# A change to a kernel

A Trainium2 kernel in Tile for eight cores. Each change is traced through the code before it is run; then its result is given, and at the end why.

## The inputs

From the reference program:

~~~python
D_MODEL = 1024
BATCH = 1
SEQ = 512
DEPTH = 1
HEAD_DIM = 64
MEM_LEN = 256
GRID_W = 64
NA_HEADS = D_MODEL // (2 * HEAD_DIM)
NA_WIN_ROWS = 8
NA_WIN_COLS = 16
DIL_PAIRS = ((128, 1), (512, 4), (2048, 16))
DIL_GROUPS = len(DIL_PAIRS)
DIL_HEADS_PER_GROUP = D_MODEL // (4 * HEAD_DIM)
DIL_HEADS = DIL_GROUPS * DIL_HEADS_PER_GROUP
DIL_BLOCK = 128
MEM_HEADS = 4
T5_BUCKETS = 32
T5_MAX_DIST = 1024
N_GROUPS = 4
EXPERTS_PER_GROUP = 8
N_EXPERTS = N_GROUPS * EXPERTS_PER_GROUP
TOP_K = 2
D_EXPERT = D_MODEL // 2
MOE_BLOCK = 256
EPS = 1e-6
NEG_INF = -1e30
NA_W = NA_HEADS * HEAD_DIM
DIL_W = DIL_HEADS * HEAD_DIM
DIL_OUT_W = DIL_HEADS_PER_GROUP * HEAD_DIM
MEM_W = MEM_HEADS * HEAD_DIM
IN_COLS = 3 * NA_W + 3 * DIL_W + MEM_W
MIX_W = NA_W + DIL_OUT_W + MEM_W
IN_SPLITS = (NA_W, 2 * NA_W, 3 * NA_W, 3 * NA_W + DIL_W, 3 * NA_W + 2 * DIL_W, 3 * NA_W + 3 * DIL_W)
kernel_name = 'hybrid_natten_dilated_memory_hmoe_encoder'
_drawn_inputs = setup_float32
def setup_float32(seed: int = 0) -> dict:
    key = jax.random.key(0)
    ks = jax.random.split(key, 18)
    f32 = jnp.float32
    def nrm(k, shape, sc):
        return jax.random.normal(k, shape, f32) * sc
    L = DEPTH
    return {
        'x': nrm(ks[0], (BATCH, SEQ, D_MODEL), 1.0),
        'mem': nrm(ks[1], (BATCH, MEM_LEN, D_MODEL), 1.0),
        'g_mix': 1.0 + nrm(ks[2], (L, D_MODEL), 0.02),
        'w_in': nrm(ks[3], (L, D_MODEL, IN_COLS), D_MODEL ** -0.5),
        'qk_gain': 1.0 + nrm(ks[4], (L, 3, 2, HEAD_DIM), 0.02),
        'na_rpb': nrm(ks[5], (L, NA_HEADS, 2 * NA_WIN_ROWS - 1, 2 * NA_WIN_COLS - 1), 0.1),
        't5_table': nrm(ks[6], (T5_BUCKETS, DIL_HEADS), 0.1),
        'g_mem': 1.0 + nrm(ks[7], (L, D_MODEL), 0.02),
        'w_mem_kv': nrm(ks[8], (L, D_MODEL, 2 * MEM_W), D_MODEL ** -0.5),
        'w_out': nrm(ks[9], (L, MIX_W, D_MODEL), MIX_W ** -0.5),
        'g_ffn': 1.0 + nrm(ks[10], (L, D_MODEL), 0.02),
        'w_r1': nrm(ks[11], (L, D_MODEL, N_GROUPS), D_MODEL ** -0.5),
        'b_r1': nrm(ks[12], (L, N_GROUPS), 0.01),
        'w_r2': nrm(ks[13], (L, D_MODEL, N_EXPERTS), D_MODEL ** -0.5),
        'b_r2': nrm(ks[14], (L, N_EXPERTS), 0.01),
        'w1': nrm(ks[15], (L, N_EXPERTS, D_MODEL, D_EXPERT), D_MODEL ** -0.5),
        'w3': nrm(ks[16], (L, N_EXPERTS, D_MODEL, D_EXPERT), D_MODEL ** -0.5),
        'w2': nrm(ks[17], (L, N_EXPERTS, D_EXPERT, D_MODEL), D_EXPERT ** -0.5),
    }
def setup_float32(seed=0):
    import zlib
    import numpy as np
    out = dict(_drawn_inputs(seed))
    spreads = {}
    factors = {'g_mix': 3.76,
     'qk_gain': 4.464,
     'na_rpb': 2.933,
     't5_table': 3.163,
     'g_mem': 8.0,
     'b_r1': 23.648,
     'b_r2': 31.448,
     'g_ffn': 8.0}
    for name, (base, spread) in spreads.items():
        noise = np.random.default_rng([zlib.crc32(name.encode()), seed]).standard_normal(out[name].shape)
        drawn = base * np.exp(spread * noise) if base else spread * noise
        out[name] = jnp.asarray(drawn.astype(out[name].dtype))
    for name, factor in factors.items():
        out[name] = (out[name] * factor).astype(out[name].dtype)
    return out
def setup_inputs():
    return {k: jnp.asarray(v).astype(jnp.bfloat16) for k, v in setup_float32(0).items()}
~~~

## The kernel

This version passes the check below. Parts that the changes do not touch are left out, as marked.

~~~python
import math
import ml_dtypes
import numpy as np
from concourse import bass, mybir
F32 = mybir.dt.float32
BF = mybir.dt.bfloat16
F16 = mybir.dt.float16
I32 = mybir.dt.int32
SYNC = mybir.DependencyInfo(mybir.DependencyClass.Sync, mybir.DependencyReason.DATA)
AF = mybir.ActivationFunctionType
OP = mybir.AluOpType
AX = mybir.AxisListType
AP = bass.AP
EPS = 1e-6
NEG = -1e30
GROUPS = [list(range(8))]
ALL = ("core_a", "core_b", "hbm")
def input_shard_spec():
    return {
        "w1": (None, ALL, None, None),
        "w3": (None, ALL, None, None),
        "w2": (None, ALL, None, None),
    }
def t5_bucket(rel):
    rel = np.asarray(rel)
    n = np.abs(rel)
    upper = (rel > 0).astype(np.int64) * 16
    nf = np.maximum(n, 1).astype(np.float32)
    large = 8 + (np.log(nf / np.float32(8)) / np.float32(math.log(1024 / 8)) * np.float32(8)).astype(np.int64)
    return upper + np.where(n < 8, n, np.minimum(large, 15))
def bias_onehots():
    oh = np.zeros((2, 33, 8, 256), np.float32)
    n = np.arange(-127, 128)
    for s in range(2):
        deltas = [-1, 0, 1] + ([1, 2, 3] if s == 0 else [-3, -2, -1])
        vecs = [(4 * n + dl, 64, 1) for dl in deltas] + [(4 * n, 256, 4), (4 * n, 1024, 16)]
        for v, (d, half, dil) in enumerate(vecs):
            ok = (np.abs(d) <= half) & (d % dil == 0)
            b = t5_bucket(d)
            idx = np.where(ok, b, 32)
            oh[s, idx, v, np.arange(255)] = 1.0
    return oh.reshape(2, 33, 2048)
def na_masks():
    i = np.arange(128)
    cc = 15 - i % 16
    m = np.zeros((128, 3, 2, 4, 8, 4), np.float32)
    j = np.arange(16)
    def window(c, kc):
        c0 = np.clip(c - 8, 0, 48)
        return np.where((kc[None, :] >= c0[:, None]) & (kc[None, :] < c0[:, None] + 16), 0.0, NEG)
    edge = np.where(j < 8, 56 + j, j - 8)
    for v, (c, ka, kb) in enumerate(((cc, edge, 8 + j), (16 + cc, 8 + j, 24 + j), (48 + cc, 40 + j, edge))):
        m[:, v, 0] = window(c, ka).reshape(128, 4, 1, 4)
        m[:, v, 1] = window(c, kb).reshape(128, 4, 1, 4)
    return m.reshape(128, 768)
def consts():
    eye = np.eye(128, dtype=np.float32)
    tri = (np.arange(128)[:, None] <= np.arange(128)[None, :]).astype(np.float32)
    i = np.arange(128)
    permd, permn = np.zeros((128, 128), np.float32), np.zeros((128, 128), np.float32)
    permd[127 - ((i % 8) * 16 + (i // 8 - 2) % 16), i] = 1.0
    permn[(7 - i // 4 % 8) * 16 + 15 - (4 * (i // 32) + i % 4), i] = 1.0
    iota = np.broadcast_to(np.arange(1, 65, dtype=np.float32), (128, 64))
    return np.concatenate([eye, permd, permn, tri, np.ones((128, 128), np.float32), iota, na_masks()], axis=1)
def kernel(tc, ins, outs):
    nc = tc.nc
    V, S, T, G, Y = nc.vector, nc.scalar, nc.tensor, nc.gpsimd, nc.sync
    bf16 = ml_dtypes.bfloat16
    c16_d = nc.inline_tensor(consts().astype(bf16), name="c16")
    sel = np.zeros((128, 4, 64), np.float32)
    for a in range(4):
        sel[np.arange(128), a, 16 * a + np.arange(128) % 16] = 1.0
    sel_d = nc.inline_tensor(sel.reshape(128, 256).astype(bf16), name="sel16")
    eye_d = nc.inline_tensor(np.eye(128, dtype=np.float32), name="eye32")
    oh_d = nc.inline_tensor(bias_onehots().astype(bf16), name="t5oh")
    ms_d = nc.dram_tensor("ms_scratch", [512], F32)
    tv_d = nc.dram_tensor("t5_scratch", [8 * 256], BF)
    rp_d = nc.dram_tensor("rpb_scratch", [512], BF)
    pid = Y.partition_id()
    s_y, j_y = pid % 2, pid // 2
    pid_g = G.partition_id()
    s_g, j_g = pid_g % 2, pid_g // 2
    pid_a = S.partition_id()
    s_a = pid_a % 2
    pid_t = T.partition_id()
    s_t = pid_t % 2
    x_in, mem_in, w_in, wm_in = ins["x"][0], ins["mem"][0], ins["w_in"][0], ins["w_mem_kv"][0]
    import contextlib
    with contextlib.ExitStack() as es:
        P1 = es.enter_context(tc.sbuf_pool(name="persist", bufs=1))
        PS = es.enter_context(tc.psum_pool(name="psS", bufs=3))
        PT = es.enter_context(tc.psum_pool(name="psT", bufs=2))
        def ps_s(shape, dt=F32, name="sbank"):
            return PS.tile(shape, dt, name=name, tag="S")
        def ps_t(shape, dt=F32, name="tbank"):
            return PT.tile(shape, dt, name=name, tag="T")
        E1s = contextlib.ExitStack()
        E1 = E1s.enter_context(tc.sbuf_pool(name="early", bufs=1))
        W = E1s.enter_context(tc.sbuf_pool(name="work", bufs=2))
        R1s = contextlib.ExitStack()
        R1 = R1s.enter_context(tc.sbuf_pool(name="proj", bufs=1, side="right"))
        w1s = P1.tile([128, 4, 8, 512], BF, name="w1s")
        w3s = P1.tile([128, 4, 8, 512], BF, name="w3s")
        wo = P1.tile([128, 3, 4, 1024], BF, name="wo")
        with tc.manual_schedule(engines={mybir.EngineType.PE, mybir.EngineType.Activation, mybir.EngineType.DVE, mybir.EngineType.Pool, mybir.EngineType.SP}):
            wz = P1.tile([128, 512], BF, name="wz")
            V.memset(wz[:], 0.0)
            tiny = P1.tile([128, 1], F32, name="tiny")
            def warm(n, after=None):
                wp = ps_t([64, 512])
                for i in range(n):
                    m = T.matmul(wp[:], lhsT=wz[:, 0:64], rhs=wz[:], start=True, stop=True)
                    if i == 0 and after is not None:
                        tc.add_manual_dep(m.ins, after.ins.name, SYNC, reason="keeps the clock up")
            S.activation(out=tiny[:], in_=wz[:, 0:1], func=AF.Exp)
            warm(9)
            c16 = P1.tile([128, 1472], BF, name="c16")
            x = R1.tile([128, 4, 1024], BF, name="x")
            wd = R1.tile([128, 8, 10, 64], BF, name="wd")
            wn = R1.tile([128, 8, 3, 64], BF, name="wn")
            mm = R1.tile([128, 2, 1024], BF, name="mm")
            wm = R1.tile([128, 8, 2, 64], BF, name="wm")
            eye = P1.tile([128, 128], F32, name="eye")
            gx = P1.tile([128, 8], BF, name="gx")
            gm = P1.tile([128, 8], BF, name="gm")
            gf = P1.tile([128, 8], BF, name="gf")
            gains = P1.tile([128, 6], BF, name="gains")
            S.dma_start(out=c16[:, 0:128], in_=c16_d[:, 0:128])
            S.dma_start(out=gx[:], in_=ins["g_mix"][0].rearrange("(p k) -> p k", k=8))
            S.dma_start(out=gm[:], in_=ins["g_mem"][0].rearrange("(p k) -> p k", k=8))
            for c2 in range(2):
                for p0, nx, off in ((16, 14, 0), (0, 2, 56)):
                    Y.dma_start(
                        out=x[p0:p0 + 8 * nx, 2 * c2:2 * c2 + 2, :],
                        in_=AP(x_in.tensor, x_in.offset + (off + 2 * c2) * 1024, [[4096, nx], [65536, 8], [1024, 2], [1, 1024]]),
                    )
            w_pk = w_in.rearrange("(p k) c -> p k c", k=8)
            gsrc = ins["qk_gain"][0].rearrange("a b d -> d (a b)")
            for n, k in enumerate((0, 4, 1, 5, 2, 6, 3, 7)):
                Y.dma_start(out=wd[:, k], in_=AP(w_pk.tensor, w_pk.offset + 1536 + 64 * j_y + 4096 * k, [[8 * 4096, 128], [256, 10], [1, 64]]))
# ... lines 141 to 148 left out
            for h in range(2):
                Y.dma_start(out=gains[64 * h:64 * h + 64, :], in_=gsrc)
            Y.dma_start(out=gf[:], in_=ins["g_ffn"][0].rearrange("(p k) -> p k", k=8))
            idb, permd, permn, tri, ones, iota = (c16[:, o:o + n] for o, n in ((0, 128), (128, 128), (256, 128), (384, 128), (512, 128), (640, 64)))
            namask = c16[:, 704:1472].rearrange("p (v h x r c) -> p v h x r c", v=3, h=2, x=4, r=8)
            wr = P1.tile([128, 8, 36], BF, name="wr")
            Y.dma_start(out=wr[:, :, 0:4], in_=ins["w_r1"][0].rearrange("(p k) n -> p k n", k=8))
            Y.dma_start(out=wr[:, :, 4:36], in_=ins["w_r2"][0].rearrange("(p k) n -> p k n", k=8))
            rb = P1.tile([64, 36], BF, name="rb")
            Y.dma_start(out=rb[:, 0:4], in_=ins["b_r1"][0:1, :].to_broadcast([64, 4]))
            Y.dma_start(out=rb[:, 4:36], in_=ins["b_r2"][0:1, :].to_broadcast([64, 32]))
            xr = P1.tile([64, 1024], BF, name="xr")
            for c in range(4):
                Y.dma_start(out=xr[16 * c:16 + 16 * c, :], in_=AP(x_in.tensor, x_in.offset + pid * 65536 + 1024 * c, [[4096, 16], [1, 1024]]))
            sel = P1.tile([128, 4, 64], BF, name="sel")
            Y.dma_start(out=sel[:], in_=sel_d.rearrange("p (a t) -> p a t", a=4))
            wo_in = ins["w_out"][0]
            chain = []
            def bulk(out, in_):
                d = Y.dma_start(out=out, in_=in_)
                if len(chain) >= 3:
                    tc.add_manual_dep(d.ins, chain[-3].ins.name, SYNC, reason="few in flight")
                chain.append(d)
            for k2 in range(2):
                bulk(wo[:, 0, 2 * k2:2 * k2 + 2], wo_in[0:512].rearrange("(q k) c -> q k c", k=4)[:, 2 * k2:2 * k2 + 2])
            for kind in range(2):
                for j in range(4):
                    bulk(wo[32 * j:32 * j + 32, 1 + kind].rearrange("p k c -> p (k c)"), AP(wo_in.tensor, wo_in.offset + 1024 * (512 + 256 * kind + 64 * j), [[0, 2], [4096, 16], [1, 4096]]))
            for e in range(4):
                for w_s, nm in ((w1s, "w1"), (w3s, "w3")):
                    for k2 in range(4):
                        if 8 * e + 4 * (nm == "w3") + k2 < 26:
                            bulk(w_s[:, e, 2 * k2:2 * k2 + 2], ins[nm][0][e].rearrange("(p k) f -> p k f", k=8)[:, 2 * k2:2 * k2 + 2])
            snd = P1.tile([64, 8, 3, 64], F16, name="snd")
            t5c = E1.tile([33, 3], BF, name="t5c")
            V.memset(t5c[:], NEG)
            rpz = E1.tile([1, 512], BF, name="rpz")
            V.memset(rpz[:], 0.0)
            toh = R1.tile([33, 2048], BF, name="toh")
            t5s = ins["t5_table"]
            G.dma_start(out=rpz[0:1, 8:473], in_=ins["na_rpb"][0][bass.ds(pid_g, 1)].rearrange("o r c -> o (r c)"))
            G.dma_start(out=toh[:], in_=oh_d[bass.ds(s_g, 1)].rearrange("o p c -> p (o c)"))
            G.dma_start(out=t5c[0:32, :], in_=AP(t5s.tensor if hasattr(t5s, "tensor") else t5s, j_g + 0, [[12, 32], [4, 3]]))
            gx32 = P1.tile([128, 8], F32, name="gx32")
            gm32 = P1.tile([128, 8], F32, name="gm32")
            gf32 = P1.tile([128, 8], F32, name="gf32")
            idh = P1.tile([128, 128], F16, name="idh")
# ... lines 196 to 200 left out
            ms = E1.tile([128, 4], F32, name="ms")
            msa = E1.tile([128, 10], F32, name="msa")
            def square_sum(eng, src, dst):
                junk = W.tile([128, 1024], BF, name="junk")
                if eng is S:
                    S.activation(out=junk[:], in_=src, func=AF.Square, accum_out=dst)
                else:
                    V.scalar_tensor_tensor(out=junk[:], in0=src, scalar=1.0, in1=src, op0=OP.mult, op1=OP.mult, accum_out=dst)
            square_sum(S, x[:, 0, :], ms[:, 0:1])
            square_sum(V, x[:, 1, :], ms[:, 1:2])
            xh = R1.tile([128, 8, 512], BF, name="xh")
            xl = R1.tile([128, 8, 512], BF, name="xl")
            xk = x[:].rearrange("a r (p k) -> a r k p", k=8)
            xts = [ps_s([128, 4, 512], BF) for _ in range(2)]
            for r2 in range(2):
                for k2 in range(2):
                    for r in (2 * r2, 2 * r2 + 1):
                        for k in range(4):
                            T.transpose(xts[k2][:, k, 128 * r:128 * r + 128], xk[:, r, 4 * k2 + k, :], idb)
            for kk in (0, 4, 1, 5, 2, 6, 3, 7):
                xhv, xlv = (z[:, kk, :].rearrange("p (n c) -> p c n", c=4) for z in (xh, xl))
                xtv = xts[kk // 4][:, kk % 4, :].rearrange("p (c n) -> p c n", c=4)
                S.activation(out=xhv, in_=xtv, func=AF.Copy, scale=gx32[:, kk:kk + 1])
                V.scalar_tensor_tensor(out=xlv, in0=xtv, scalar=gx32[:, kk:kk + 1], in1=xhv, op0=OP.mult, op1=OP.subtract)
            t5p = ps_t([128, 16])
            for v in range(8):
                for h in range(2):
                    T.matmul(t5p[:, 2 * v + h:2 * v + h + 1], lhsT=toh[:, 256 * v + 128 * h:256 * v + 128 * h + 128], rhs=t5c[:, max(v - 5, 0):max(v - 5, 0) + 1], start=True, stop=True, skip_group_check=True)
            t5v = E1.tile([128, 16], BF, name="t5v")
            V.tensor_copy(out=t5v[:], in_=t5p[:])
            G.dma_start(out=tv_d[:].rearrange("(v p) -> p v", p=128), in_=t5v[:])
            nraw = E1.tile([128, 256], BF, name="nraw")
            rpt = rp_d[:]
            G.dma_start(out=nraw[:, 0:249], in_=AP(rpt.tensor, rpt.offset, [[31, 8], [1, 16], [1, 249]]))
            draw = E1.tile([128, 8, 128], BF, name="draw")
# ... lines 236 to 241 left out
            mhalf = P1.tile([128, 4], F32, name="mhalf")
            G.memset(mhalf[:], -0.5)
            ex = E1.tile([128, 10], F32, name="ex")
            rx = E1.tile([128, 10], F32, name="rx")
            exb = E1.tile([128, 26], F32, name="exb")
            def token_scales(a, n):
                sl = slice(a, a + n)
                G.tensor_scalar(out=ex[:, sl], in0=msa[:, sl], scalar1=1.0 / 1024, scalar2=EPS, op0=OP.mult, op1=OP.add)
                G.tensor_tensor(out=rx[:, sl], in0=ex[:, sl], in1=mhalf[:, 0:n], op=OP.pow)
                G.tensor_scalar(out=ex[:, sl], in0=ex[:, sl], scalar1=EPS, scalar2=None, op0=OP.mult)
            token_scales(0, 4)
            G.tensor_copy(out=exb[:, 0:14].rearrange("p (u t) -> p u t", u=2), in_=ex[:, 0:2].unsqueeze(2).to_broadcast([128, 2, 7]))
# ... lines 254 to 256 left out
            def cls_lhs(xx, k, b):
                a = xx[:, k, :]
                return AP(a.tensor, a.offset + offs[b], [list(a.ap[0]), [4, 128]], dep_tracking_offset=a.offset)
            for r in range(2):
                square_sum(S, mm[:, r, :], msa[:, 8 + r:9 + r])
            mh = R1.tile([128, 8, 256], BF, name="mh")
            ml = R1.tile([128, 8, 256], BF, name="ml")
            mk = mm[:].rearrange("a r (p k) -> a r k p", k=8)
            ua = ps_s([128, 2, 512])
            ub = ps_t([128, 4, 128])
            for n, k in enumerate((0, 4, 1, 5, 2, 6, 3, 7)):
# ... lines 268 to 275 left out
                if n == 5:
                    mts = [ps_s([128, 4, 256], BF) for _ in range(2)]
                    for kk in range(8):
                        for r in range(2):
                            T.transpose(mts[kk // 4][:, kk % 4, 128 * r:128 * r + 128], mk[:, r, kk, :], idb)
                    for kk in (0, 4, 1, 5, 2, 6, 3, 7):
                        mtk = mts[kk // 4][:, kk % 4, :]
                        S.activation(out=mh[:, kk, :], in_=mtk, func=AF.Copy, scale=gm32[:, kk:kk + 1])
                        V.scalar_tensor_tensor(out=ml[:, kk, :], in0=mtk, scalar=gm32[:, kk:kk + 1], in1=mh[:, kk, :], op0=OP.mult, op1=OP.subtract)
            sq = E1.tile([128, 18, 64], F32, name="sq")
            sq7 = sq[:, 0:14, :].rearrange("p (u t) c -> p u t c", u=2)
# ... lines 287 to 300 left out
            R1s.close()
            R2 = es.enter_context(tc.sbuf_pool(name="late", bufs=1, side="right", reuse_waits="tile"))
            w2s = R2.tile([128, 4, 4, 1024], BF, name="w2s")
            rcv = R2.tile([128, 4, 192], F16, name="rcv")
            zt = R2.tile([128, 4, 1024], BF, name="zt")
            gt = R2.tile([128, 4, 4], F32, name="gt")
            pieces = ((0, 512), (512, 768), (768, 1024))
            rc2 = [R2.tile([128, 4, c1 - c0], BF, name=f"rc2{n}") for n, (c0, c1) in enumerate(pieces)]
            fin = [R2.tile([128, 4, c1 - c0], BF, name=f"fin{n}") for n, (c0, c1) in enumerate(pieces)]
            token_scales(8, 2)
            G.tensor_copy(out=exb[:, 16:18], in_=ex[:, 8:10])
            gprod = P1.tile([128, 3], F32, name="gprod")
            gv = gains[:].rearrange("p (a b) -> p a b", b=2)
            G.tensor_tensor(out=gprod[:], in0=gv[:, :, 0], in1=gv[:, :, 1], op=OP.mult)
            G.tensor_scalar(out=gprod[:], in0=gprod[:], scalar1=0.125, scalar2=None, op0=OP.mult)
            gq2 = P1.tile([128, 1], F32, name="gq2")
            G.tensor_copy(out=gq2[0:64], in_=gprod[0:64, 2:3])
            G.tensor_copy(out=gq2[64:128], in_=gprod[64:128, 1:2])
            G.dma_start(out=msa[:, 4:8], in_=ms_d[:].rearrange("(t p) -> p t", t=4))
            dbias = E1.tile([128, 8, 128], BF, name="dbias")
# ... lines 321 to 326 left out
            nbias = E1.tile([128, 3, 2, 128], BF, name="nbias")
# ... lines 328 to 333 left out
            wr32 = P1.tile([128, 8, 36], F32, name="wr32")
            G.tensor_tensor(out=wr32[:], in0=wr[:], in1=gf[:].unsqueeze(2).to_broadcast([128, 8, 36]), op=OP.mult)
            G.tensor_copy(out=gf32[:], in_=gf[:])
            cc = es.enter_context(tc.collective(replica_groups=GROUPS, shared_outs=[t[:] for t in (rcv, zt, gt, *rc2, *fin)], sems=9))
            def rsqrt(out, in_, shape):
                n = shape[1]
                y = out
                t = W.tile([128, 18], F32, name="newt")[0:shape[0], 0:n]
                V.tensor_scalar(out=y.bitcast(I32), in0=in_.bitcast(I32), scalar1=1, scalar2=None, op0=OP.logical_shift_right)
                V.tensor_scalar(out=y.bitcast(I32), in0=y.bitcast(I32), scalar1=-1, scalar2=0x5F3759DF, op0=OP.mult, op1=OP.add)
                for _ in range(2):
                    V.tensor_tensor(out=t, in0=y, in1=y, op=OP.mult)
                    V.scalar_tensor_tensor(out=t, in0=t, scalar=-0.5, in1=in_, op0=OP.mult, op1=OP.mult)
                    V.scalar_tensor_tensor(out=y, in0=t, scalar=1.5, in1=y, op0=OP.add, op1=OP.mult)
            st = E1.tile([128, 18], F32, name="st")
            rs = E1.tile([128, 18], F32, name="rs")
# ... lines 350 to 353 left out
            qn = E1.tile([128, 2, 8, 64], F32, name="qn")
# ... lines 355 to 359 left out
            kn = E1.tile([128, 2, 64], F32, name="kn")
# ... lines 361 to 363 left out
            vd = E1.tile([128, 2, 3, 64], F16, name="vd")
            vo = E1.tile([128, 2, 64], F16, name="vo")
            vm = E1.tile([128, 2, 64], F16, name="vm")
# ... lines 367 to 372 left out
            qT = E1.tile([128, 2, 2, 128], F32, name="qT")
            k01 = E1.tile([128, 4, 128], F32, name="k01")
            k2m = E1.tile([128, 2, 128], F32, name="k2m")
# ... lines 376 to 382 left out
            sqn = W.tile([128, 1024], BF, name="junk")[:].bitcast(F32).rearrange("p (s c) -> p s c", c=64)
# ... lines 384 to 391 left out
            stn = E1.tile([128, 8], F32, name="stn")
            rn = E1.tile([128, 8], F32, name="rn")
# ... lines 394 to 396 left out
            nq = E1.tile([128, 4, 2, 64], F32, name="nq")
            vn = E1.tile([128, 4, 64], F16, name="vn")
# ... lines 399 to 402 left out
            den = E1.tile([128, 8], F32, name="den")
            mxs = E1.tile([128, 8], F32, name="mxs")
            rden = E1.tile([128, 8], F32, name="rden")
            pd = E1.tile([128, 2, 768], F16, name="pd")
            pm = E1.tile([128, 2, 256], F16, name="pm")
            pn = E1.tile([128, 4, 256], F16, name="pn")
# ... lines 409 to 423 left out
            qnT = E1.tile([64, 5, 128], F32, name="qnT")
            knT = E1.tile([64, 5, 128], F32, name="knT")
# ... lines 426 to 439 left out
            pdT = E1.tile([128, 2, 6, 128], F16, name="pdT")
# ... lines 441 to 462 left out
            pmT = E1.tile([128, 4, 128], F16, name="pmT")
# ... lines 464 to 471 left out
            pnT = E1.tile([128, 8, 128], F16, name="pnT")
# ... lines 473 to 475 left out
            osb = E1.tile([128, 4, 64], F16, name="osb")
# ... lines 477 to 491 left out
            onb = E1.tile([128, 4, 64], F16, name="onb")
            V.tensor_tensor(out=onb[:], in0=ovs[:, 4:8], in1=rden[:, 4:8].unsqueeze(2).to_broadcast([128, 4, 64]), op=OP.mult)
            ntp = ps_s([64, 4, 128], F16)
            for t in range(4):
                T.transpose(ntp[:, t, :], onb[:, t, :], idh[:])
            ndst = snd[:, :, 0, :].rearrange("p r (c x) -> p r c x", c=4)
            nsrc = ntp[:].rearrange("p t (x r c) -> p r c (t x)", r=8, x=4)
            last_snd = V.tensor_copy(out=ndst, in_=nsrc)
            warm(7, after=last_snd)
        E1s.close()
        L = es.enter_context(tc.sbuf_pool(name="late2", bufs=1, reuse_waits="tile"))
        W = es.enter_context(tc.sbuf_pool(name="work2", bufs=2, reuse_waits="tile"))
        inc = cc.remote_dma_broadcast_einops(rcv[:], snd[:].rearrange("p s k f -> p s (k f)"), remote_sem=cc.sems[0], rearrange="R (p k) S f -> S (R p) k f", sizes={"k": 4})
        cc.wait_inc(cc.sems[0], inc, acquire=[rcv[:]])
        xps = [ps_s([128, 512]) for _ in range(2)]
        xph = [xps[0][0:64], xps[1][64:128]]
        for h in range(2):
            T.matmul(xph[h], lhsT=idb[0:64, 0:64], rhs=xr[:, 512 * h:512 * h + 512], start=True, stop=False, skip_group_check=True)
        for i in range(12):
            kind, k = divmod(i, 4)
            for h in range(2):
                T.matmul(xph[h], lhsT=rcv[:, k, 64 * kind:64 * kind + 64], rhs=wo[:, kind, k, 512 * h:512 * h + 512], start=False, stop=(i == 11), skip_group_check=True)
        x2 = L.tile([64, 1024], F32, name="x2")
        ss = L.tile([64, 3], F32, name="ss")
        r2 = L.tile([64, 1], F32, name="r2")
        jk = [L.tile([64, 512], BF, name=f"jk{h}") for h in range(2)]
        z = L.tile([64, 1024], BF, name="z")
        S.activation(out=jk[0][:], in_=xph[0], func=AF.Square, scale=1.0 / 32, accum_out=ss[:, 0:1])
        V.tensor_copy(out=x2[:, 512:1024], in_=xph[1])
        S.activation(out=jk[1][:], in_=xph[1], func=AF.Square, scale=1.0 / 32, accum_out=ss[:, 1:2])
        V.tensor_copy(out=x2[:, 0:512], in_=xph[0])
        G.tensor_scalar(out=ss[:, 2:3], in0=ss[:, 0:1], scalar1=ss[:, 1:2], scalar2=EPS, op0=OP.add, op1=OP.add)
        G.tensor_tensor(out=r2[:], in0=ss[:, 2:3], in1=mhalf[0:64, 0:1], op=OP.pow)
        S.activation(out=z[:, 0:512], in_=xph[0], func=AF.Copy, scale=r2[:])
        V.tensor_scalar(out=z[:, 512:1024], in0=xph[1], scalar1=r2[:], scalar2=None, op0=OP.mult)
        inc = cc.remote_dma_broadcast_einops(zt[:], z[:], remote_sem=cc.sems[1], repeat="R (a p) f -> S (R p) a f", sizes={"a": 4})
        cc.wait_inc(cc.sems[1], inc, acquire=[zt[:]])
        x2v = x2[:].rearrange("t (p k) -> t k p", k=8)
        x2T = [L.tile([128, 4, 64], F32, name=f"x2T{q}") for q in range(2)]
        xtp = [ps_t([128, 4, 64]) for _ in range(2)]
        for k in range(8):
            T.transpose(xtp[k // 4][:, k % 4, :], x2v[:, k, :], eye[0:64, 0:64])
        S.copy(out=x2T[0][:], in_=xtp[0][:])
        V.tensor_copy(out=x2T[1][:], in_=xtp[1][:])
        lg = ps_t([64, 36])
        for k in range(8):
            T.matmul(lg[:], lhsT=x2T[k // 4][:, k % 4, :], rhs=wr32[:, k, :], start=(k == 0), stop=(k == 7))
        Lg = L.tile([64, 36], F32, name="Lg")
        lgop = V.scalar_tensor_tensor(out=Lg[:], in0=lg[:], scalar=r2[:], in1=rb[:], op0=OP.mult, op1=OP.add)
        warm(6, after=lgop)
        sm = L.tile([64, 4], F32, name="sm")
        e1 = L.tile([64, 4], F32, name="e1")
        V.tensor_reduce(out=sm[:, 0:1], in_=Lg[:, 0:4], axis=AX.X, op=OP.max, negate=True)
        S.activation(out=e1[:], in_=Lg[:, 0:4], func=AF.Exp, bias=sm[:, 0:1], accum_out=sm[:, 1:2])
        pen = L.tile([64, 4], F32, name="pen")
        V.tensor_scalar(out=pen[:], in0=Lg[:, 0:4], scalar1=sm[:, 0:1], scalar2=0.0, op0=OP.add, op1=OP.is_lt)
        Lm = L.tile([64, 4, 8], F32, name="Lm")
        V.scalar_tensor_tensor(out=Lm[:], in0=pen[:].unsqueeze(2).to_broadcast([64, 4, 8]), scalar=NEG, in1=Lg[:, 4:36].rearrange("t (g e) -> t g e", g=4), op0=OP.mult, op1=OP.add)
        Lf = Lm[:].rearrange("t g e -> t (g e)")
        t8 = L.tile([64, 8], F32, name="t8")
        V.max(out=t8[:], in_=Lf)
        dl = L.tile([64, 32], F32, name="dl")
        V.tensor_scalar(out=dl[:], in0=Lf, scalar1=t8[:, 0:1], scalar2=None, op0=OP.subtract)
        msk = L.tile([64, 32], F32, name="msk")
        V.tensor_scalar(out=msk[:], in0=Lf, scalar1=t8[:, 1:2], scalar2=None, op0=OP.is_ge)
        e2 = L.tile([64, 32], F32, name="e2")
        S.activation(out=e2[:], in_=dl[:], func=AF.Exp)
        S.activation(out=tiny[0:64], in_=e2[:, 0:1], func=AF.Silu)
        e2m = L.tile([64, 32], F32, name="e2m")
        V.scalar_tensor_tensor(out=e2m[:], in0=e2[:], scalar=1.0, in1=msk[:], op0=OP.mult, op1=OP.mult, accum_out=sm[:, 2:3])
        V.tensor_scalar(out=sm[:, 3:4], in0=sm[:, 2:3], scalar1=sm[:, 1:2], scalar2=None, op0=OP.mult)
        V.reciprocal(out=sm[:, 3:4], in_=sm[:, 3:4])
        gate = L.tile([64, 8, 4], F32, name="gate")
        V.tensor_scalar(out=gate[:].rearrange("t s e -> t (s e)"), in0=e2m[:], scalar1=sm[:, 3:4], scalar2=None, op0=OP.mult)
        inc = cc.remote_dma_broadcast_einops(gt[:], gate[:], remote_sem=cc.sems[2], rearrange="R (a p) S e -> S (R p) a e", sizes={"a": 4})
        cc.wait_inc(cc.sems[2], inc, acquire=[gt[:]])
        mk = L.tile([128, 4, 4], BF, name="mk")
        V.tensor_scalar(out=mk[:], in0=gt[:], scalar1=0.0, scalar2=None, op0=OP.is_gt)
        ghl = L.tile([128, 4, 2, 4], BF, name="ghl")
        cum = ps_t([128, 5, 4])
        for a in range(4):
            for b in range(a):
                T.matmul(cum[:, a, :], lhsT=ones, rhs=mk[:, b, :], start=(b == 0), stop=False, skip_group_check=True)
            T.matmul(cum[:, a, :], lhsT=tri, rhs=mk[:, a, :], start=(a == 0), stop=True, skip_group_check=True)
        for a in range(4):
            T.matmul(cum[:, 4, :], lhsT=ones, rhs=mk[:, a, :], start=(a == 0), stop=(a == 3), skip_group_check=True)
        pos = L.tile([128, 16], BF, name="pos")
        posop = V.tensor_tensor(out=pos[:].rearrange("p (a e) -> p a e", a=4), in0=cum[:, 0:4], in1=mk[:], op=OP.mult)
        warm(4, after=posop)
        pos32 = L.tile([128, 16], F32, name="pos32")
        def onehot(out, p):
            V.tensor_tensor(out=out[:].rearrange("p a (e s) -> p (a e) s", s=64), in0=p[:].unsqueeze(2).to_broadcast([128, 16, 64]), in1=iota.unsqueeze(1).to_broadcast([128, 16, 64]), op=OP.is_equal)
        oneh = L.tile([128, 4, 256], BF, name="oneh")
        onehot(oneh, pos)
        cnt = L.tile([1, 1], I32, name="cnt")
        V.tensor_reduce(out=cnt[:], in_=cum[0:1, 4, :], axis=AX.X, op=OP.max)
        V.tensor_tensor(out=pos32[:].rearrange("p (a e) -> p a e", a=4), in0=cum[:, 0:4], in1=mk[:], op=OP.mult)
        V.tensor_copy(out=ghl[:, :, 0, :], in_=gt[:])
        V.tensor_tensor(out=ghl[:, :, 1, :], in0=gt[:], in1=ghl[:, :, 0, :], op=OP.subtract)
        povs = L.tile([128, 1, 512], F32, name="povs")
        povf = L.tile([128, 4, 1024], BF, name="povf")
        G.memset(povf[:], 0.0)
        part = [L.tile([128, 4, c1 - c0], BF, name=f"part{n}") for n, (c0, c1) in enumerate(pieces)]
        zv = zt[:].rearrange("t a (p k) -> t a k p", k=8)
        def gather(oh, xg):
            for k in range(8):
                gp = (ps_t if k % 2 else ps_s)([128, 256])
                for a in range(4):
                    T.matmul(gp[:], lhsT=zv[:, a, k, :], rhs=oh[:, a, :], start=(a == 0), stop=(a == 3))
                if k % 2 == 0:
                    S.activation(out=xg[:, k, :], in_=gp[:], func=AF.Copy, scale=gf32[:, k:k + 1])
                else:
                    V.tensor_scalar(out=xg[:, k, :], in0=gp[:], scalar1=gf32[:, k:k + 1], scalar2=None, op0=OP.mult)
        def slot_side(oh, sT, gs):
            stp = ps_s([128, 8, 128], BF)
            gsp = ps_t([128, 2, 8])
            for pr in range(2):
                for a in range(4):
                    T.transpose(stp[:, 4 * pr + a, :], oh[:, a, 128 * pr:128 * pr + 128], idb)
            for pr in range(2):
                for a in range(4):
                    T.matmul(gsp[:, pr, :], lhsT=oh[:, a, 128 * pr:128 * pr + 128], rhs=ghl[:, a].rearrange("p h e -> p (h e)"), start=(a == 0), stop=(a == 3), skip_group_check=True)
            S.copy(out=sT[:].rearrange("p r a t -> p (r a t)"), in_=stp[:].rearrange("p r t -> p (r t)"))
            gsb = W.tile([128, 2, 8], F32, name="gsb")
            V.tensor_copy(out=gsb[:], in_=gsp[:])
            for pr in range(2):
                for h in range(2):
                    rows = slice(64 * h, 64 * h + 64)
                    e = 2 * pr + h
                    V.tensor_tensor(out=gs[rows, pr:pr + 1], in0=gsb[rows, pr, e:e + 1], in1=gsb[rows, pr, 4 + e:5 + e], op=OP.add)
        def ffn1(e, xg, act):
            hp = ps_t([128, 2, 4, 64])
            for wi, w in enumerate((w1s, w3s)):
                wv = w[:, e].rearrange("p k (f m) -> p k m f", m=4)
                for m in range(4):
                    for k in range(8):
                        T.matmul(hp[:, wi, m, :], lhsT=wv[:, k, m, :], rhs=xg[:, k, 64 * e:64 * e + 64], start=(k == 0), stop=(k == 7), skip_group_check=True)
            sl = W.tile([128, 4, 64], F32, name="sl")
            S.activation(out=sl[:], in_=hp[:, 0], func=AF.Silu)
            V.tensor_tensor(out=act[:, e], in0=sl[:], in1=hp[:, 1], op=OP.mult)
        def ffn2(n, pr, act, yp):
            c0, c1 = pieces[n]
            for m in range(4):
                for h in range(2):
                    T.matmul(yp[64 * h:64 * h + 64, :], lhsT=act[:, 2 * pr + h, m, :], rhs=w2s[:, 2 * pr + h, m, c0:c1], start=(m == 0), stop=(m == 3), skip_group_check=True)
        def gated(yp, gs, ysb):
            S.activation(out=ysb[:, 0, :], in_=yp[0], func=AF.Copy, scale=gs[:, 0:1])
            V.tensor_scalar(out=ysb[:, 1, :], in0=yp[1], scalar1=gs[:, 1:2], scalar2=None, op0=OP.mult)
        def scatter(n, sT, ysb, add):
            c0, c1 = pieces[n]
            for a in range(4):
                op_ = (ps_s, ps_t)[a % 2]([128, 512])[:, 0:c1 - c0]
                by_pe = not add and a % 2 == 0
                for pr in range(2):
                    T.matmul(op_, lhsT=sT[:, pr, a, :], rhs=ysb[:, pr, :], start=(pr == 0), stop=(pr == 1 and not by_pe))
                more = povf[:, a, c0:c1]
                if by_pe:
                    T.matmul(op_, lhsT=idb, rhs=more, start=False, stop=True)
                    S.copy(out=part[n][:, a], in_=op_)
                else:
                    V.tensor_tensor(out=more if add else part[n][:, a], in0=op_, in1=more, op=OP.add)
        xg = L.tile([128, 8, 256], BF, name="xg")
        sT = L.tile([128, 2, 4, 128], BF, name="sT")
        gs = L.tile([128, 2], F32, name="gs")
        act = L.tile([128, 4, 4, 64], BF, name="act")
        ysb = [L.tile([128, 2, c1 - c0], BF, name=f"ysb{n}") for n, (c0, c1) in enumerate(pieces)]
        cv = nc.values_load(cnt[0:1, 0:1], min_val=0, max_val=512)
        over = (cv + 63) // 64 - 1
        with tc.If(over > 0):
            posw = L.tile([128, 16], F32, name="posw")
            oh_ = L.tile([128, 4, 64], BF, name="oh_o")
            V.tensor_copy(out=posw[:], in_=pos32[:])
            with tc.For_i(0, over):
                V.tensor_scalar(out=posw[:], in0=posw[:], scalar1=64.0, scalar2=None, op0=OP.subtract)
                with tc.For_i(0, 4) as e:
                    one = bass.ds(e, 1)
                    xg_ = xg[:, :, 0:64]
                    V.tensor_tensor(out=oh_[:], in0=posw[:].rearrange("p (a e) -> p a e", a=4)[:, :, one].to_broadcast([128, 4, 64]), in1=iota.unsqueeze(1).to_broadcast([128, 4, 64]), op=OP.is_equal)
                    gp = ps_t([128, 8, 64])
                    for k in range(8):
                        for a in range(4):
                            T.matmul(gp[:, k, :], lhsT=zv[:, a, k, :], rhs=oh_[:, a, :], start=(a == 0), stop=(a == 3), skip_group_check=True)
                    V.tensor_tensor(out=xg_, in0=gp[:], in1=gf32[:].unsqueeze(2).to_broadcast([128, 8, 64]), op=OP.mult)
                    stp = ps_t([64, 4, 128], BF)
                    for a in range(4):
                        T.transpose(stp[:, a, :], oh_[:, a, :], idb)
                    S.copy(out=sT[0:64, 0], in_=stp[:])
                    gsp = ps_t([64, 2])
                    for a in range(4):
                        T.matmul(gsp[:], lhsT=oh_[:, a, :], rhs=ghl[:, a, :, one].rearrange("p h o -> p (h o)"), start=(a == 0), stop=(a == 3))
                    V.tensor_reduce(out=gs[0:64, 0:1], in_=gsp[:], axis=AX.X, op=OP.add)
                    hp = ps_s([64, 2, 512])
                    for wi, w in enumerate((w1s, w3s)):
                        for k in range(8):
                            T.matmul(hp[:, wi, :], lhsT=xg[:, k, 0:64], rhs=w[:, one, k, :].rearrange("p o f -> p (o f)"), start=(k == 0), stop=(k == 7))
                    slo = povs[0:64, 0]
                    S.activation(out=slo, in_=hp[:, 0], func=AF.Silu)
                    V.tensor_tensor(out=ysb[0][0:64, 0, :], in0=slo, in1=hp[:, 1], op=OP.mult)
                    atp = ps_t([128, 4, 64], BF)
                    for m in range(4):
                        T.transpose(atp[:, m, :], ysb[0][0:64, 0, :].rearrange("t (f m) -> t m f", m=4)[:, m, :], idb[0:64, 0:64])
                    V.tensor_copy(out=act[:, 0], in_=atp[:])
                    yp = ps_s([64, 2, 512])
                    for n in range(2):
                        for m in range(4):
                            T.matmul(yp[:, n, :], lhsT=act[:, 0, m, :], rhs=w2s[:, one, m, 512 * n:512 * n + 512].rearrange("p o d -> p (o d)"), start=(m == 0), stop=(m == 3))
                    V.tensor_scalar(out=ysb[0][0:64], in0=yp[:], scalar1=gs[0:64, 0:1], scalar2=None, op0=OP.mult)
                    for a in range(4):
                        op_ = ps_s([128, 2, 512])
                        for n in range(2):
                            T.matmul(op_[:, n, :], lhsT=sT[0:64, 0, a, :], rhs=ysb[0][0:64, n, :], start=True, stop=True)
                        V.tensor_tensor(out=povf[:, a], in0=op_[:].rearrange("p n d -> p (n d)"), in1=povf[:, a], op=OP.add)
        for n in range(2):
            late = [(w_s[:, 3, 2 * k2:2 * k2 + 2], ins[nm][0][3].rearrange("(p k) f -> p k f", k=8)[:, 2 * k2:2 * k2 + 2])
                    for w_s, nm in ((w1s, "w1"), (w3s, "w3")) for k2 in range(4) if 24 + 4 * (nm == "w3") + k2 >= 26] if n == 0 else []
            late += [(w2s[:, e, :, 512 * n:512 * n + 512], ins["w2"][0][e].rearrange("(p m) d -> p m d", m=4)[:, :, 512 * n:512 * n + 512]) for e in range(4)]
            for out, in_ in late:
                bulk(out, in_)
        gather(oneh, xg)
        ffn1(0, xg, act)
        slot_side(oneh, sT, gs)
        for e in range(1, 4):
            ffn1(e, xg, act)
        fo = [L.tile([64, c1 - c0], BF, name=f"fo{n}") for n, (c0, c1) in enumerate(pieces)]
        def y_of(n):
            c0, c1 = pieces[n]
            yp = [(ps_t if n == 1 else ps_s)([128, 512])[:, 0:c1 - c0] for _ in range(2)]
            for pr in range(2):
                ffn2(n, pr, act, yp[pr])
            return yp
        def send(n):
            inc = cc.remote_dma_broadcast_einops(rc2[n][:], part[n][:], remote_sem=cc.sems[3 + n], rearrange="R (S p) a f -> S (R p) a f", sizes={"p": 16})
            cc.wait_inc(cc.sems[3 + n], inc, acquire=[rc2[n][:]])
        def reduce_and_store(n):
            c0, c1 = pieces[n]
            rp = ps_t([64, 512])[:, 0:c1 - c0]
            for a in range(4):
                T.matmul(rp, lhsT=sel[:, a, :], rhs=rc2[n][:, a, :], start=(a == 0), stop=(a == 3))
            V.tensor_tensor(out=fo[n][:], in0=rp, in1=x2[:, c0:c1], op=OP.add)
            inc = cc.remote_dma_broadcast_einops(fin[n][:], fo[n][:], remote_sem=cc.sems[6 + n], repeat="R (a p) f -> S (R p) a f", sizes={"a": 4})
            cc.wait_inc(cc.sems[6 + n], inc, acquire=[fin[n][:]])
            Y.dma_start(out=outs[0][0].rearrange("(q a) d -> q a d", a=4)[:, :, c0:c1], in_=fin[n][:])
        ys = y_of(0)
        gated(ys, gs, ysb[0])
        ys = y_of(1)
        scatter(0, sT, ysb[0], False)
        send(0)
        gated(ys, gs, ysb[1])
        ys = y_of(2)
        scatter(1, sT, ysb[1], False)
        send(1)
        gated(ys, gs, ysb[2])
        scatter(2, sT, ysb[2], False)
        send(2)
        for n in range(3):
            reduce_and_store(n)
~~~

## The check

Each version is built for the chip and then run in the instruction-level simulator with its race detector on. The run must end, and the outputs must be finite and agree with the reference within bounds. A version can fail by a data race, a semaphore race, a deadlock, NaN or inf, wrong values, a read of memory that it has not written, or a refusal by the build. The simulator fills memory that was never written with NaN and refuses most reads of bytes that still belong to an earlier tile. Tile gives a tile its slot at its first write; tiles of one tag take their slots in the order in which the code first writes them, while other ready work may be reordered; a deadlock over slots is found when the kernel is built.

## Change 1, to the kernel above

~~~diff
--- before.py
+++ after.py
@@ -60,7 +60,7 @@
     permd, permn = np.zeros((128, 128), np.float32), np.zeros((128, 128), np.float32)
     permd[127 - ((i % 8) * 16 + (i // 8 - 2) % 16), i] = 1.0
     permn[(7 - i // 4 % 8) * 16 + 15 - (4 * (i // 32) + i % 4), i] = 1.0
-    iota = np.broadcast_to(np.arange(1, 65, dtype=np.float32), (128, 64))
+    iota = np.broadcast_to(np.where(np.arange(1,65)>24,9999,np.arange(1,65)).astype(np.float32), (128, 64))
     return np.concatenate([eye, permd, permn, tri, np.ones((128, 128), np.float32), iota, na_masks()], axis=1)
 def kernel(tc, ins, outs):
     nc = tc.nc
@@ -566,7 +566,7 @@
         inc = cc.remote_dma_broadcast_einops(gt[:], gate[:], remote_sem=cc.sems[2], rearrange="R (a p) S e -> S (R p) a e", sizes={"a": 4})
         cc.wait_inc(cc.sems[2], inc, acquire=[gt[:]])
         mk = L.tile([128, 4, 4], BF, name="mk")
-        V.tensor_scalar(out=mk[:], in0=gt[:], scalar1=0.0, scalar2=None, op0=OP.is_gt)
+        mop = V.tensor_scalar(out=mk[:], in0=gt[:], scalar1=0.0, scalar2=None, op0=OP.is_gt)
         ghl = L.tile([128, 4, 2, 4], BF, name="ghl")
         cum = ps_t([128, 5, 4])
         for a in range(4):
@@ -656,13 +656,20 @@
         act = L.tile([128, 4, 4, 64], BF, name="act")
         ysb = [L.tile([128, 2, c1 - c0], BF, name=f"ysb{n}") for n, (c0, c1) in enumerate(pieces)]
         cv = nc.values_load(cnt[0:1, 0:1], min_val=0, max_val=512)
-        over = (cv + 63) // 64 - 1
+        over = (cv + 23) // 24 - 1
+        for n in range(2):
+            late = [(w_s[:, 3, 2 * k2:2 * k2 + 2], ins[nm][0][3].rearrange("(p k) f -> p k f", k=8)[:, 2 * k2:2 * k2 + 2])
+                    for w_s, nm in ((w1s, "w1"), (w3s, "w3")) for k2 in range(4) if 24 + 4 * (nm == "w3") + k2 >= 26] if n == 0 else []
+            late += [(w2s[:, e, :, 512 * n:512 * n + 512], ins["w2"][0][e].rearrange("(p m) d -> p m d", m=4)[:, :, 512 * n:512 * n + 512]) for e in range(4)]
+            for out, in_ in late:
+                bulk(out, in_)
+                tc.add_manual_dep(chain[-1].ins, mop.ins.name, SYNC, reason="behind the gates")
         with tc.If(over > 0):
             posw = L.tile([128, 16], F32, name="posw")
             oh_ = L.tile([128, 4, 64], BF, name="oh_o")
             V.tensor_copy(out=posw[:], in_=pos32[:])
             with tc.For_i(0, over):
-                V.tensor_scalar(out=posw[:], in0=posw[:], scalar1=64.0, scalar2=None, op0=OP.subtract)
+                V.tensor_scalar(out=posw[:], in0=posw[:], scalar1=24.0, scalar2=None, op0=OP.subtract)
                 with tc.For_i(0, 4) as e:
                     one = bass.ds(e, 1)
                     xg_ = xg[:, :, 0:64]
@@ -701,12 +708,6 @@
                         for n in range(2):
                             T.matmul(op_[:, n, :], lhsT=sT[0:64, 0, a, :], rhs=ysb[0][0:64, n, :], start=True, stop=True)
                         V.tensor_tensor(out=povf[:, a], in0=op_[:].rearrange("p n d -> p (n d)"), in1=povf[:, a], op=OP.add)
-        for n in range(2):
-            late = [(w_s[:, 3, 2 * k2:2 * k2 + 2], ins[nm][0][3].rearrange("(p k) f -> p k f", k=8)[:, 2 * k2:2 * k2 + 2])
-                    for w_s, nm in ((w1s, "w1"), (w3s, "w3")) for k2 in range(4) if 24 + 4 * (nm == "w3") + k2 >= 26] if n == 0 else []
-            late += [(w2s[:, e, :, 512 * n:512 * n + 512], ins["w2"][0][e].rearrange("(p m) d -> p m d", m=4)[:, :, 512 * n:512 * n + 512]) for e in range(4)]
-            for out, in_ in late:
-                bulk(out, in_)
         gather(oneh, xg)
         ffn1(0, xg, act)
         slot_side(oneh, sT, gs)
~~~

### Trace

1. Hunks in order.
   - `iota`: entries 25..64 become 9999; columns 640..703 of `c16`, shape unchanged.
   - `mop = ...`: names the instruction that writes `mk`.
   - `over`: 64 becomes 24 in the trip count. The 14 late loads (w1s/w3s expert 3, w2s) move ahead of `tc.If`, each with a Sync edge to `mop`.
   - `posw` step: 64.0 becomes 24.0.
   - The old load block after the If goes.

2. Constants. `np.where(...)` has 64 entries, is cast to float32, broadcast to (128, 64), then cast to bf16. 1..24 are exact in bf16; 9999 becomes 9984. Could 9984 match a position? Positions are at most 512 and `posw` only falls, so columns 25..64 of every one-hot are zero.

3. Main pass. `onehot(oneh, pos)` uses bf16 positions. Values above 256 may round, but not to 24 or below. Tokens at positions 1..24 of each expert get a slot; unrouted tokens have 0 and match nothing. The empty slots give zero columns in `gp`, zero gates in `gs` and zero rows in the scatter, all finite.

4. Trip count. cnt=20: 43//24-1 = 0, If skipped. cnt=24: 47//24-1 = 0. cnt=25: 48//24-1 = 1. cnt=50: 73//24-1 = 2. cnt=0: -1, so `over > 0` is false. At the bound 512: 535//24-1 = 21, and 22 passes of 24 cover 528. The divisor 24 is not a power of two, unlike 64; Bass expressions are lowered to register operations, and no printed line shows a restriction on the divisor. This remains a modest unknown.

5. Loop by hand, cnt=50. `posw` starts as `pos32`, exact float32. Trip 1 subtracts 24: positions 25..48 match 1..24. Trip 2, the last: 49..72 match, covering 49 and 50. Main-pass tokens have gone to 0 or below. No token is taken twice or dropped, since the step, the divisor and the last live iota are all 24.

6. Does the body read bytes that nobody wrote? With 1024 assignments over 32 experts, the mean is 32, so the loop is likely to run on most or all cores. It reads `w[:, one, k, :]` and `w2s[:, one, m, ...]`. The early list issues flat indices below 26, leaving w1 k2=2,3 and w3 k2=0..3 of expert 3: 6 loads. w2s adds 4 experts for each of 2 halves: 8. All 14 are now traced before the If, so the body's reads get RAW edges to them. In the old place these bytes would have been read unwritten by a taken branch; the move closes that.

7. Body shapes. `hp` [64,2,512] F32 is 4 KiB, two banks, in tag S; 3 S slots use 6 banks and 2 T slots use 2, total 8. `xg[:, k, 0:64]`, `act[:, 0]` [128,4,64], `ysb[0][0:64]` [64,2,512] and `sT[0:64, 0]` [64,4,128] fit their writers and readers. The `(f m)` split matches w2's `(p m) d`. The 2-bank `yp` and `op_` give each 512-column matmul its own bank, as the Trainium skill's PSUM page requires. The eight `gp` groups in one bank run one after another, so a later start clears bits of a finished sum only.

8. Result path. `povf` is zeroed by `G.memset` before the If, added to by V per expert and slice, then read in `scatter`, by identity matmul or by V. The overflow product therefore reaches `part`. The additional bf16 rounding of `povf` is the same size as that of `part`.

9. Is there a cycle through the new edges? Each load waits on `mop`, which waits on `mk`'s input `gt`; the gate send precedes it in the code, and no step up to `mop` reads w2s or the rest of expert 3. `chain[-3]` points only backwards. The loads then feed the loop on the same core, and none waits on another core's loop. Different trip counts per core only delay the later `cc.sems[3+n]` sends.

10. Reuse. After the loop, `gather`, `slot_side` and `ffn1` overwrite `xg`, `sT`, `gs`, `act`; `gated` overwrites `ysb[0]`. These are the same tiles, so Tile's WAR/WAW tracking orders them, and the back edge is a full barrier. `posw` carries across trips on V behind that barrier.

11. Weighing. No fault was found. The riskiest access is the w2s read in the now exercised loop, closed by the loads traced ahead of `with tc.If(over > 0):`. Remaining doubt is the division by 24 and dynamic paths seldom run. The forecast is a pass.

Verdict before the run: it passes the check (chance of passing: 77 in 100).

### Result

The version passed the check.

## Why change 1 passed

A near version read memory that it had not written, or went out of bounds:

~~~text
concourse.bass_interp.WorkerFailure: Worker process crashed during simulation: 1 (exit code 1), 2 (exit code 1), 3 (exit code 1), 4 (exit code 1), 5 (exit code 1), 6 (exit code 1), 7 (exit code 1), 8 (exit code 1)
Worker 1 raised RuntimeError: Attempt to read data for sbuf tensor w2s_587 (id: 54) accessed memory that's uninitialized
(The other workers' errors are in this exception's `raised`, and on stderr.)
~~~

From that version to this one:

~~~diff
--- before.py
+++ after.py
@@ -567,5 +567,5 @@
         cc.wait_inc(cc.sems[2], inc, acquire=[gt[:]])
         mk = L.tile([128, 4, 4], BF, name="mk")
-        V.tensor_scalar(out=mk[:], in0=gt[:], scalar1=0.0, scalar2=None, op0=OP.is_gt)
+        mop = V.tensor_scalar(out=mk[:], in0=gt[:], scalar1=0.0, scalar2=None, op0=OP.is_gt)
         ghl = L.tile([128, 4, 2, 4], BF, name="ghl")
         cum = ps_t([128, 5, 4])
@@ -658,4 +658,11 @@
         cv = nc.values_load(cnt[0:1, 0:1], min_val=0, max_val=512)
         over = (cv + 23) // 24 - 1
+        for n in range(2):
+            late = [(w_s[:, 3, 2 * k2:2 * k2 + 2], ins[nm][0][3].rearrange("(p k) f -> p k f", k=8)[:, 2 * k2:2 * k2 + 2])
+                    for w_s, nm in ((w1s, "w1"), (w3s, "w3")) for k2 in range(4) if 24 + 4 * (nm == "w3") + k2 >= 26] if n == 0 else []
+            late += [(w2s[:, e, :, 512 * n:512 * n + 512], ins["w2"][0][e].rearrange("(p m) d -> p m d", m=4)[:, :, 512 * n:512 * n + 512]) for e in range(4)]
+            for out, in_ in late:
+                bulk(out, in_)
+                tc.add_manual_dep(chain[-1].ins, mop.ins.name, SYNC, reason="behind the gates")
         with tc.If(over > 0):
             posw = L.tile([128, 16], F32, name="posw")
@@ -702,10 +709,4 @@
                             T.matmul(op_[:, n, :], lhsT=sT[0:64, 0, a, :], rhs=ysb[0][0:64, n, :], start=True, stop=True)
                         V.tensor_tensor(out=povf[:, a], in0=op_[:].rearrange("p n d -> p (n d)"), in1=povf[:, a], op=OP.add)
-        for n in range(2):
-            late = [(w_s[:, 3, 2 * k2:2 * k2 + 2], ins[nm][0][3].rearrange("(p k) f -> p k f", k=8)[:, 2 * k2:2 * k2 + 2])
-                    for w_s, nm in ((w1s, "w1"), (w3s, "w3")) for k2 in range(4) if 24 + 4 * (nm == "w3") + k2 >= 26] if n == 0 else []
-            late += [(w2s[:, e, :, 512 * n:512 * n + 512], ins["w2"][0][e].rearrange("(p m) d -> p m d", m=4)[:, :, 512 * n:512 * n + 512]) for e in range(4)]
-            for out, in_ in late:
-                bulk(out, in_)
         gather(oneh, xg)
         ffn1(0, xg, act)
~~~

The easiest place to break is the overflow body's weight reads. With 24 usable slots, `over = (cv + 23) // 24 - 1` exceeds 0 once any local expert holds 25 tokens, and 1024 assignments over 32 experts average 32, so some core must take the branch. The body then reads `w2s[:, one, m, 512 * n:512 * n + 512]` and `w[:, one, k, :]`.

In the near version the only loads of `w2s`, and six of the loads of expert 3's `w1s`/`w3s`, were traced after the If. Tile draws dependencies from earlier accesses in trace order, so the body's reads had no writer before them. The run stopped with "sbuf tensor w2s_587 (id: 54) accessed memory that's uninitialized".

The passing version differs by placing the same `bulk(out, in_)` loop before `with tc.If(over > 0):`, so those reads depend on the loads. The added edge to `mop` only delays each load until the gates have arrived; it makes nothing written. Which of the two changes suffices alone was not run.

The rule comes from the code and the message: where a branch is taken, a tile's load must be traced before the branch's reads of it. In the kernel before the change the loads also followed the If; there the 64-slot threshold protected the reads, provided no expert exceeded 64 tokens.

On a chip. No chip run of this version is shown, and a pass in the simulator leaves that open.

The trace in hindsight. The forecast was right. Step 6 decided it: it counted the 14 loads, placed them before the If, and said the old place would have left the bytes unwritten for a taken branch, which is the near version's failure. The pass settles the doubt of steps 4 and 11: the division by 24 builds and the loop gives right values. Step 4 left the divisor's legality open, with no printed line to decide it; step 6's expectation that the loop runs on most or all cores was an estimate. The near version's message shows it for worker 1 only: all eight workers crashed, but the other seven errors are not printed.

To carry over. When a threshold is lowered so that a seldom taken branch now runs, list every buffer its body reads and check that each load is traced before those reads, not after the branch.
